# A change to a kernel

A Trainium2 kernel in Tile. Each change is traced through the code before it is run; then its result is given, and at the end why.

## The inputs

From the reference program:

~~~python
D_MODEL = 1024
BATCH = 1
SEQ = 256
DEPTH = 2
MLA_HEADS = 8
MLA_NOPE_DIM = 64
MLA_ROPE_DIM = 32
MLA_V_DIM = 64
MLA_Q_LORA = 256
MLA_KV_LORA = 128
ROPE_THETA = 10000.0
FOX_HEADS = 8
FOX_HEAD_DIM = 64
Q_BLOCK = 128
D_FF = 3584
N_EXPERTS = 8
TOP_K = 2
RMS_EPS = 1e-6
MLA_WIDTH = MLA_HEADS * MLA_V_DIM
FOX_WIDTH = FOX_HEADS * FOX_HEAD_DIM
MLA_QK_DIM = MLA_NOPE_DIM + MLA_ROPE_DIM
IN_WIDTHS = (MLA_Q_LORA, MLA_KV_LORA, MLA_ROPE_DIM, FOX_WIDTH, FOX_WIDTH, FOX_WIDTH, FOX_HEADS, D_MODEL, D_MODEL)
IN_COLS = sum(IN_WIDTHS)
N_DENSE = (DEPTH + 1) // 2
N_MOE = DEPTH // 2
kernel_name = "hybrid_mla_fox_gated_moe_adaln"
_drawn_inputs = setup_inputs
def setup_inputs(seed: int = 0) -> dict:
    key = jax.random.key(seed)
    ks = iter(jax.random.split(key, 40))
    def nrm(shape, scale):
        return jax.random.normal(next(ks), shape, jnp.float32) * scale
    def gain(shape):
        return 1.0 + nrm(shape, 0.02)
    x = nrm((BATCH, SEQ, D_MODEL), 1.0)
    c = nrm((BATCH, D_MODEL), 1.0)
    offsets = jax.random.randint(next(ks), (BATCH, 1), 0, 2048, dtype=jnp.int32)
    positions = offsets + jnp.arange(SEQ, dtype=jnp.int32)[None, :]
    return {
        "x": x,
        "c": c,
        "positions": positions,
        "ada_w": nrm((DEPTH, 2, D_MODEL, 3 * D_MODEL), 0.5 * D_MODEL ** -0.5),
        "ada_b": nrm((DEPTH, 2, 3 * D_MODEL), 0.02),
        "norm_mix_g": gain((DEPTH, D_MODEL)),
        "norm_ffn_g": gain((DEPTH, D_MODEL)),
        "w_in": nrm((DEPTH, D_MODEL, IN_COLS), D_MODEL ** -0.5),
        "b_forget": jax.random.uniform(next(ks), (DEPTH, FOX_HEADS), jnp.float32, 1.0, 4.0),
        "q_norm_g": gain((DEPTH, MLA_Q_LORA)),
        "w_uq": nrm((DEPTH, MLA_Q_LORA, MLA_HEADS * MLA_QK_DIM), MLA_Q_LORA ** -0.5),
        "kv_norm_g": gain((DEPTH, MLA_KV_LORA)),
        "w_ukv": nrm((DEPTH, MLA_KV_LORA, MLA_HEADS * (MLA_NOPE_DIM + MLA_V_DIM)), MLA_KV_LORA ** -0.5),
        "w_branch_mla": nrm((DEPTH, MLA_WIDTH, D_MODEL), MLA_WIDTH ** -0.5),
        "w_branch_fox": nrm((DEPTH, FOX_WIDTH, D_MODEL), FOX_WIDTH ** -0.5),
        "w_out": nrm((DEPTH, D_MODEL, D_MODEL), D_MODEL ** -0.5),
        "dense_w_gate": nrm((N_DENSE, D_MODEL, D_FF), D_MODEL ** -0.5),
        "dense_w_up": nrm((N_DENSE, D_MODEL, D_FF), D_MODEL ** -0.5),
        "dense_w_down": nrm((N_DENSE, D_FF, D_MODEL), D_FF ** -0.5),
        "moe_w_router": nrm((N_MOE, D_MODEL, N_EXPERTS), D_MODEL ** -0.5),
        "moe_w_gate": nrm((N_MOE, N_EXPERTS, D_MODEL, D_FF), D_MODEL ** -0.5),
        "moe_w_up": nrm((N_MOE, N_EXPERTS, D_MODEL, D_FF), D_MODEL ** -0.5),
        "moe_w_down": nrm((N_MOE, N_EXPERTS, D_FF, D_MODEL), D_FF ** -0.5),
        "final_norm_g": gain((D_MODEL,)),
    }
def setup_inputs(seed=0):
    import zlib
    import numpy as np
    out = dict(_drawn_inputs(seed))
    spreads = {}
    factors = {'norm_mix_g': 8.0,
     'norm_ffn_g': 3.563,
     'q_norm_g': 8.0,
     'kv_norm_g': 8.0,
     'final_norm_g': 2.908}
    for name, (base, spread) in spreads.items():
        noise = np.random.default_rng([zlib.crc32(name.encode()), seed]).standard_normal(out[name].shape)
        drawn = base * np.exp(spread * noise) if base else spread * noise
        out[name] = __import__('jax').numpy.asarray(drawn.astype(out[name].dtype))
    for name, factor in factors.items():
        out[name] = (out[name] * factor).astype(out[name].dtype)
    return out
~~~

## The kernel

This version passes the check below. Parts that the changes do not touch are left out, as marked.

~~~python
# ... lines 1 to 4 stand in the diff
from concourse._compat import with_exitstack
F32 = mybir.dt.float32
F32R = mybir.dt.float32r
BF16 = mybir.dt.bfloat16
I32 = mybir.dt.int32
AF = mybir.ActivationFunctionType
OP = mybir.AluOpType
AX = mybir.AxisListType
P = 128
D = 1024
KT = D // P
S = 256
NT = S // P
DEPTH = 2
# ... lines 19 to 21 left out
NE = 8
EPS = 1e-6
# ... lines 24 to 27 left out
            0.009999999776482582, 0.005623413249850273, 0.003162277629598975, 0.0017782794311642647,
            0.0010000000474974513, 0.000562341301701963, 0.0003162277571391314, 0.00017782794020604342]
C1 = 6.28125
C2 = 0.0019340515136718750
C3 = TWO_PI - C1 - C2
MAGIC = 12582912.0
# ... lines 34 to 39 stand in the diff
    if DBG is not None:
        DBG(name, ap)
class Unit:
    def __init__(self, parts, zero=None):
        self.parts = parts
        self.zero = zero
# ... lines 46 to 49 left out
def trunk(
    ctx: ExitStack,
# ... lines 52 to 57 left out
):
    nc = tc.nc
    PSUM = bass.MemoryType.PSUM
    cst = ctx.enter_context(tc.tile_pool(name="cst", bufs=1))
    wp = ctx.enter_context(tc.tile_pool(name="wp", bufs=1))
    sm = ctx.enter_context(tc.tile_pool(name="sm", bufs=2))
    ps = ctx.enter_context(tc.tile_pool(name="ps", bufs=1, space=PSUM))
    dr = ctx.enter_context(tc.tile_pool(name="dr", bufs=1, space=bass.MemoryType.DRAM))
    def pA():
        return ps.tile([P, 512], F32, tag="A", name="pA", bufs=4)
    def pB():
        return ps.tile([P, 512], F32, tag="B", name="pB", bufs=4)
    mm = nc.tensor.matmul
    act = nc.scalar.activation
# ... lines 72 to 77 stand in the diff
        def __init__(self):
            self.chunks = []
            self.items = []
            self.nd = 0
            self.ni = 0
            self.out = []
# ... lines 84 to 88 left out
            self.gates = []
        def chunk(self, loads, items):
            ch = {"loads": loads, "tile": None}
            self.chunks.append(ch)
            for k, it in enumerate(items):
                self.items.append((ch, it, k == len(items) - 1))
        def dma(self):
# ... lines 96 to 103 left out
            t = pool.tile([P, 2048], F32, tag=tag, name="raw", bufs=bufs)
            ch["tile"] = t
            for dst, src in ch["loads"]:
                nc.sync.dma_start(dst(t), src)
        def prime(self):
            for _ in range(RAW_BUFS):
                self.dma()
        def widen(self, pool, n):
# ... lines 112 to 114 left out
            for _ in range(n):
                self.dma()
        def step(self):
            with ExitStack() as order:
                for ins in self.gates:
                    order.enter_context(tc.issue_after(ins))
                self.step_()
        def step_(self):
            ch, it, last = self.items[self.ni]
# ... lines 124 to 127 left out
            else:
# ... lines 129 to 133 left out
                for dst, src in it.parts:
                    act(dst(hi), src(raw), AF.Copy)
                for dst, src in it.parts:
                    tt(dst(lo), src(raw), dst(hi), op=OP.subtract)
                self.out.append((hi, lo))
            if last:
                self.dma()
        def run_deferred(self, force=False):
            rest = []
            for n, fn in self.deferred:
                if force or n <= 0:
                    fn()
                else:
                    rest.append((n - 1, fn))
            self.deferred = rest
        def defer(self, n, fn):
# ... lines 150 to 158 stand in the diff
                take(p)
            self.held = []
        def pop(self):
            self.run_deferred()
            self.popped += 1
# ... lines 164 to 166 left out
    W = Stream()
    full = lambda n=2048: (lambda t: t[:, :n])
    grid = lambda n, k=KT, a=0, b=None: (
        lambda t: t[:, :k * n].rearrange("p (k f) -> p k f", f=n)[:, :, a:n if b is None else b])
    rows = lambda w: w.rearrange("(k p) f -> p k f", p=P)
    def chunk_ws(w, a, n=256):
        W.chunk([(grid(n, w.shape[0] // P), rows(w[:, a:a + n]))], [Unit([(full(w.shape[0] // P * n),) * 2])])
    def chunk_wm(w, a):
        for h in range(2):
            W.chunk([(grid(512, 4), rows(w[512 * h:512 * h + 512, a:a + 512]))], [Unit([(full(),) * 2])])
    def chunk_rows(w, r):
        for h in range(2):
            W.chunk([(grid(D, 2), rows(w[r + 256 * h:r + 256 * h + 256, :]))], [Unit([(full(),) * 2])])
    def chunk_in_a(l):
        chunk_ws(w_in[l], 0)
        raw_a = lambda a, b: grid(160, KT, a, b)
        raw_f = lambda t: t[:, KT * 160:KT * 168].rearrange("p (k f) -> p k f", f=8)
        dst = lambda a, b: grid(256, KT, a, b)
# ... lines 185 to 187 left out
        W.chunk([(raw_a(0, 160), rows(w_in[l][:, 256:416])), (raw_f, rows(w_in[l][:, 1952:1960]))],
                [Unit(parts, zero=dst(136, 160))])
    def chunk_lora(l):
        raw_q = lambda a, b: (lambda t: t[:, :1536].rearrange("p (k h f) -> p k h f", k=2, h=H)[:, :, :, a:b])
        dst = lambda a, b: (lambda t: t[:].rearrange("p (k h f) -> p k h f", k=2, h=H)[:, :, :, a:b])
        W.chunk([(grid(768, 2), rows(w_uq[l]))],
                [Unit([(dst(0, 96), raw_q(0, 96)), (dst(96, 112), raw_q(80, 96)), (dst(112, 128), raw_q(64, 80))])])
        W.chunk([(full(1024), w_ukv[l])],
                [Unit([(lambda t, b=b: t[:, b * 512:b * 512 + 512].rearrange("p (h f) -> p h f", f=HD),
                        grid(P, H, b * HD, b * HD + HD)) for b in range(2)])])
    def chunk_ada(l, i, j, fn):
        for h in range(2):
            W.chunk([(grid(512, 4), rows(ada_w[l, i][512 * h:512 * h + 512, j * 512:j * 512 + 512]))],
                    [Work(lambda raw, h=h: fn(raw, h))])
    xp = ctx.enter_context(tc.tile_pool(name="xp", bufs=1))
# ... lines 203 to 218 left out
    nc.gpsimd.iota(jp, pattern=[[1, P]], base=0, channel_multiplier=-1)
    ident = cst.tile([P, P], F32, name="ident")
    ts(ident, jp, 0.0, None, op0=OP.is_equal)
    ones = cst.tile([P, P], F32, name="ones")
# ... lines 223 to 236 left out
    pt = pA()
    nc.tensor.transpose(pt[:, 128:142], prm2, ident[:14, :14])
    nc.tensor.transpose(pt[:, 0:128], prm, ident)
    nc.scalar.copy(prmc2, pt[:, 128:142])
    sc = cst.tile([P, KT], F32, name="sc")
    act(sc, prmc2[:, 0:8], AF.Silu)
    nc.scalar.copy(prmc, pt[:, 0:128])
    mod = [[cst.tile([P, 24], F32, name=f"mod{l}{i}") for i in range(2)] for l in range(DEPTH)]
    gsc = [[cst.tile([P, KT], F32, name=f"gsc{l}{i}") for i in range(2)] for l in range(DEPTH)]
    gate_b = {}
    accs = {}
    def ada_acc(raw, h):
        w3 = grid(512, 4)(raw)
        if h == 0:
            accs[0] = sm.tile([P, 512], F32, tag="acc", name="acc")
        a = accs[0]
        for k in range(4):
            s_ = sc[:, 4 * h + k:4 * h + k + 1]
            if h == 0 and k == 0:
                ts(a, w3[:, k, :], s_, None, op0=OP.mult)
            else:
                stt(a, w3[:, k, :], s_, a, op0=OP.mult, op1=OP.add)
        return a
    def ada_sum(p, a, start=True):
        for b in range(4):
            mm(p[:, b:b + 1], a[:, b * P:b * P + P], ones[:, 0:1], start=start and b == 0, stop=b == 3,
               skip_group_check=True)
    def ada_cols(l, i, j, a):
        p = pA()
        ada_sum(p, a)
        ada_take(l, i, j, p)
    def ada_take(l, i, j, p):
        s = slice(4 * j, 4 * j + 4)
        pb = 24 * (2 * l + i)
        tt(mod[l][i][:, s], p[:, 0:4], prmc[:, pb + 4 * j:pb + 4 * j + 4], op=OP.add)
        if j in (2, 3):
            g0 = (96 if i == 0 else 112) + 8 * l + 4 * (j - 2)
            stt(gsc[l][i][:, 4 * (j - 2):4 * (j - 2) + 4], mod[l][i][:, s], 1.0, prmc[:, g0:g0 + 4],
                op0=OP.add, op1=OP.mult)
    def ada_first(l, i, j):
        def fn(raw, h):
            if h == 0:
                ada_acc(raw, h)
                return
# ... lines 281 to 291 stand in the diff
            a = ada_acc(raw, h)
            if h == 1 and n is None:
                W.hold(a, lambda p: ada_take(l, i, j, p), ada_sum)
            elif h == 1:
                W.defer(n, lambda: ada_cols(l, i, j, a))
        return fn
    def ada_bcast_fn(l, i, j):
        def fn(raw, h):
            a = ada_acc(raw, h)
            def take(p):
                o = (j - 4) * 512
                tt(gate_b["g"][:, o:o + 512], p, gate_b["b"][:, o:o + 512], op=OP.add)
            if h == 1:
                W.hold(a, take, lambda p, a_: mm(p, ones, a_, start=True, stop=True))
# ... lines 306 to 349 left out
    last = None
    for e in range(NE):
        for j in range(7):
# ... lines 353 to 356 left out
            last = (e, j)
# ... lines 358 to 364 left out
    pt = pB()
# ... lines 366 to 368 left out
    def rope_tables(pool):
# ... lines 370 to 372 left out
        ts(ang, kk, invc, None, op0=OP.mult)
        ts(kk, ang, 1.0 / TWO_PI, None, op0=OP.mult)
        ts(kk, kk, MAGIC, None, op0=OP.add)
        ts(kk, kk, -MAGIC, None, op0=OP.add)
        for cc in (C1, C2, C3):
            stt(ang, kk, -cc, ang, op0=OP.mult, op1=OP.add)
        ts(ang, ang, 3.1415925, -3.1415925, op0=OP.min, op1=OP.max)
        act(kk, ang, AF.Sin, scale=0.5)
        act(trig[:, 2, :], ang, AF.Sin)
        tt(kk, kk, kk, op=OP.mult)
        ts(trig[:, 0, :], kk, -2.0, 1.0, op0=OP.mult, op1=OP.add)
        ts(trig[:, 1, :], trig[:, 2, :], sgn, None, op0=OP.mult)
        nc.vector.tensor_copy(trig[64:96, 2, :], trig[64:96, 0, :])
        nc.vector.tensor_copy(trig[96:128, 2, :], trig[96:128, 1, :])
    xT = xp.tile([P, KT, S], F32, tag="xT", name="xT")
    for g in range(4):
        p = pA()
        for kk_ in range(2):
            for t in range(NT):
                k = 2 * g + kk_
                nc.tensor.transpose(p[:, kk_ * S + t * P:kk_ * S + t * P + P], xs[:, t, k * P:k * P + P], ident)
        nc.scalar.copy(xT[:, 2 * g:2 * g + 2, :], p)
# ... lines 395 to 397 left out
    class Sums:
# ... lines 399 to 402 left out
        def add(self, k):
            sq = sm.tile([P, S], F32, tag="sq", name="sq", bufs=3)
            act(sq, xT[:, k, :], AF.Square)
# ... lines 406 to 409 left out
            else:
                n = sm.tile([P, S], F32, tag="ssum", name="ssum", bufs=2)
                nc.gpsimd.tensor_tensor(n, self.t, sq, op=OP.add)
                self.t = n
        def part(self, sq, first, last):
            if first:
                self.p = pB()
# ... lines 417 to 444 stand in the diff
        v = pool.tile([P, 512], F32, tag="t1", name="rmv", bufs=1)
        r = pool.tile([P, 512], F32, tag="t0", name="rms", bufs=1)
        y = sm.tile([P, 512], F32, tag="acc", name="rmy")
        for a, b, n in spans:
            act(v[:, a:b], pss[:, a:b], AF.Identity, bias=epsc, scale=1.0 / n)
        act(r[:, :w], v[:, :w], AF.Ln)
        act(r[:, :w], r[:, :w], AF.Exp, scale=-0.5)
        tt(y[:, :w], r[:, :w], r[:, :w], op=OP.mult)
        stt(y[:, :w], y[:, :w], -0.5, v[:, :w], op0=OP.mult, op1=OP.mult)
        stt(r[:, :w], y[:, :w], 1.5, r[:, :w], op0=OP.add, op1=OP.mult)
        return r
    def modulate(l, i, pss):
        _, r = norm_of(pss, W.late_pe) if isinstance(pss, Sums) else pss
        hh = hl.tile([P, KT, S], F32R, tag="hh", name="hh")
        hL = hl.tile([P, KT, S], F32R, tag="hl", name="hL")
        for k in range(KT):
            u = sm.tile([P, S], F32, tag="u", name="u", bufs=2)
            stt(u, xT[:, k, :], gsc[l][i][:, k:k + 1], r, op0=OP.mult, op1=OP.mult)
            a = act(hh[:, k, :], u, AF.Identity, bias=mod[l][i][:, k:k + 1])
            v = stt(hL[:, k, :], u, mod[l][i][:, k:k + 1], hh[:, k, :], op0=OP.add, op1=OP.subtract)
            if k == GK:
                W.gates = [a.ins, v.ins]
        W.late_dve()
        return hh, hL
    def ws3(o, wh, wl, xh, xl, start, stop, **kw):
        mm(o, wh, xh, start=start, stop=False, **kw)
        mm(o, wh, xl, start=False, stop=False, **kw)
        mm(o, wl, xh, start=False, stop=stop, **kw)
    def wm3(o, wh, wl, xh, xl, start, stop):
        mm(o, xh, wh, start=start, stop=False)
        mm(o, xh, wl, start=False, stop=False)
        mm(o, xl, wh, start=False, stop=stop)
    def unit_ws(o, u, xh, xl, kts=KT, n=256, m0=0):
        h3 = u[0][:, :kts * n].rearrange("p (k f) -> p k f", f=n)
        l3 = u[1][:, :kts * n].rearrange("p (k f) -> p k f", f=n)
        for m in range(2):
            f = slice((m0 + m) * P, (m0 + m) * P + P)
            for k in range(kts):
                ws3(o[:, m * S:m * S + S], h3[:, k, f], l3[:, k, f], xh[:, k, :], xl[:, k, :], k == 0, k == kts - 1)
    def mixer(l, pss, router=None):
        with tc.tile_pool(name=f"me{l}", bufs=1, reuse_waits="tile") as me, \
                tc.tile_pool(name=f"mx{l}", bufs=1, reuse_waits="tile") as mx, \
                tc.tile_pool(name=f"mw{l}", bufs=2, reuse_waits="tile") as mw:
# ... lines 488 to 595 left out
            def att_s(i):
# ... lines 597 to 613 left out
                for t, (a0, a1) in enumerate(((0, 1), (1, 3))):
                    act(pr_[:, a0 * P:a1 * P], pr_[:, a0 * P:a1 * P], AF.Exp, bias=mx_[:, 2 + t:3 + t],
                        accum_out=mx_[:, 4 + t:5 + t])
# ... lines 617 to 625 left out
                pt_ = mw.tile([P, 3 * P], F32, tag="pt", name="pt", bufs=2)
# ... lines 627 to 693 left out
            for half in range(2):
                pp = []
# ... lines 696 to 710 left out
            pss = Sums((6, 7))
# ... lines 712 to 722 left out
    def dense(pss):
        with tc.tile_pool(name="ff", bufs=2, reuse_waits="tile") as fp:
            hh, hL = modulate(0, 1, pss)
            yp = [pB() for _ in range(4)]
            def down(prev, u, first, last):
                ah, al = prev
                h3 = u[0][:].rearrange("p (a f) -> p a f", f=D)
                l3 = u[1][:].rearrange("p (a f) -> p a f", f=D)
                for a in range(2):
                    for m in range(KT):
                        o = yp[m // 2][:, (m % 2) * S:(m % 2) * S + S]
                        f = slice(m * P, m * P + P)
                        ws3(o, h3[:, a, f], l3[:, a, f], ah[:, a, :], al[:, a, :],
                            first and a == 0 and m % 2 == 0, last and a == 1 and m % 2 == 1, skip_group_check=True)
            q = []
            nd = 0
            for i in range(14):
                pg, pu = pA(), pA()
                unit_ws(pg, W.pop(), hh, hL)
                sl = fp.tile([P, 512], F32, tag="sl", name="sl")
                act(sl, pg, AF.Silu)
                unit_ws(pu, W.pop(), hh, hL)
                tt(sl, sl, pu, op=OP.mult)
# ... lines 746 to 748 left out
                act(ah, sl3, AF.Copy)
                tt(al, sl3, ah, op=OP.subtract)
                q.append((ah, al))
                if (i >= 2 and i % 2 == 0) or i == 13:
                    for _ in range(2):
                        down(q.pop(0), W.pop(), nd == 0, nd == 13)
                        nd += 1
            pss2 = Sums((1, 3, 5, 7))
            for m in range(KT):
                stt(xT[:, m, :], yp[m // 2][:, (m % 2) * S:(m % 2) * S + S], mod[0][1][:, 16 + m:17 + m], xT[:, m, :],
                    op0=OP.mult, op1=OP.add)
                pss2.add(m)
            return pss2
    def moe(l, pss):
        with tc.tile_pool(name="ma", bufs=1, reuse_waits="tile") as ma, \
                tc.tile_pool(name="rx", bufs=1, reuse_waits="tile") as rx, \
# ... lines 765 to 811 stand in the diff
                oh = mv.tile([P, NT, 2 * P], F32R, tag="oh", name="oh")
                for t in range(NT):
# ... lines 814 to 837 stand in the diff
                a = e % 2
                p = pB()
                for t in range(NT):
                    mm(p[:, 0:S], oh[:, t, a * P:a * P + P], idr[:, P - t * P:P - t * P + S],
                       start=(t == 0), stop=(t == NT - 1))
                o = mv.tile([P, S], F32R, tag="oht", name="oht")
                act(o, p[:, 0:S], AF.Copy)
                OHT[e] = o
            def scatter(e, yh, yl):
                o = OHT.pop(e)
                for t in range(NT):
                    for g in range(2):
                        f = slice(g * 512, g * 512 + 512)
                        p = pB()
                        mm(p, o[:, t * P:t * P + P], yh[:, f], start=True, stop=False)
                        mm(p, o[:, t * P:t * P + P], yl[:, f], start=False, stop=True)
                        if e == 0:
                            ts(acc[:, t, f], p, comb[:, t, e:e + 1], None, op0=OP.mult)
                        else:
                            stt(acc[:, t, f], p, comb[:, t, e:e + 1], acc[:, t, f], op0=OP.mult, op1=OP.add)
            tasks = []
            Y = {}
            def proj(p, e):
                xh, xl = XG[e - e % 2]
                o = (e % 2) * P
                for half in range(2):
                    u = W.pop()
                    for k in range(4):
                        kk2 = 4 * half + k
                        wm3(p, u[0][:, k * 512:k * 512 + 512], u[1][:, k * 512:k * 512 + 512],
                            xh[:, kk2, o:o + P], xl[:, kk2, o:o + P], kk2 == 0, kk2 == KT - 1)
            def trans(a):
                p = pB()
                for k in range(4):
                    nc.tensor.transpose(p[:, k * P:k * P + P], a[:, k * P:k * P + P], ident)
                ah = mv.tile([P, 4, P], F32R, tag="ath", name="ath")
                al = mv.tile([P, 4, P], F32R, tag="atl", name="atl")
                act(ah, p, AF.Copy)
                tt(al, p[:].rearrange("p (a s) -> p a s", a=4), ah, op=OP.subtract)
                return ah, al
            def down(e, j, at):
                ah, al = at
                if j == 0:
                    Y[e] = [pB() for _ in range(2)]
                for half in range(2):
                    u = W.pop()
                    for k in range(2):
                        f = 2 * half + k
                        for g in range(2):
                            w0 = k * D + g * 512
                            wm3(Y[e][g], u[0][:, w0:w0 + 512], u[1][:, w0:w0 + 512], ah[:, f, :], al[:, f, :],
                                j == 0 and f == 0, j == 6 and f == 3)
                if j == 6:
                    yh = ma.tile([P, D], F32R, tag="yh", name="yh")
                    yl = ma.tile([P, D], F32R, tag="yl", name="yl")
                    for g in range(2):
                        f = slice(g * 512, g * 512 + 512)
                        act(yh[:, f], Y[e][g], AF.Copy)
                        tt(yl[:, f], Y[e][g], yh[:, f], op=OP.subtract)
                    Y[e] = (yh, yl)
# ... lines 898 to 906 stand in the diff
            prev = None
            for e in range(NE):
                for j in range(7):
                    pg = pA()
                    proj(pg, e)
                    at = None
# ... lines 913 to 918 stand in the diff
                    tt(sl, sl, pu, op=OP.mult)
                    if j == 6 and e % 2 == 1 and e + 1 < NE:
                        onehot(e + 1)
                        gather(e + 1)
                    if prev is not None:
                        down(prev[0], prev[1], at)
                    prev = (e, j, sl)
                    if j == 0 and e > 0:
                        onehot_t(e - 1)
                    if j == 1 and e > 0:
                        scatter(e - 1, *Y.pop(e - 1))
            at = trans(prev[2])
# ... lines 931 to 937 stand in the diff
            dbg("x2", x2)
            dbg("gb", gate_b["g"])
            fs = mo.tile([P, 4], F32, tag="fs", name="fs")
            for t in range(NT):
                tt(acc[:, t, :], acc[:, t, :], gate_b["g"], op=OP.mult)
                tt(acc[:, t, :], acc[:, t, :], x2[:, t, :], op=OP.add)
                act(x2[:, t, :], acc[:, t, :], AF.Square, accum_out=fs[:, t:t + 1])
            act(fs[:, 2:4], fs[:, 0:2], AF.Sqrt, bias=epsc, scale=1.0 / D)
            nc.vector.reciprocal(fs[:, 2:4], fs[:, 2:4])
            for t in range(NT):
                stt(acc[:, t, :], acc[:, t, :], fs[:, 2 + t:3 + t], gfin, op0=OP.mult, op1=OP.mult)
                nc.sync.dma_start(out[0, t * P:t * P + P, :], acc[:, t, :])
    rank = cst.tile([P, NT, NE], F32, name="rank")
    comb = cst.tile([P, NT, NE], F32, name="comb")
# ... lines 952 to 960 stand in the diff
    tri = cst.tile([P, P], BF16, name="tri")
    ts(tri, jp, 0.0, None, op0=OP.is_gt)
# ... lines 963 to 1013 stand in the diff
                wg = moe_w_gate[0][bass.ds(i, 1)].rearrange("o d f -> (o d) f")
                wu = moe_w_up[0][bass.ds(i, 1)].rearrange("o d f -> (o d) f")
                wd = moe_w_down[0][bass.ds(i, 1)].rearrange("o f d -> (o f) d")
                def weights(src, k):
                    t = wp.tile([P, 2048], F32, tag="raw", name="raw", bufs=RAW_BUFS)
                    nc.sync.dma_start(t[:].rearrange("p (k f) -> p k f", k=k), rows(src))
                    hi = wp.tile([P, 2048], F32R, tag="hi", name="hi", bufs=HL_BUFS)
                    lo = wp.tile([P, 2048], F32R, tag="lo", name="lo", bufs=HL_BUFS)
                    act(hi, t, AF.Copy)
                    tt(lo, t, hi, op=OP.subtract)
                    return hi, lo
                oh = mv.tile([P, NT, 2 * P], F32R, tag="oh", name="oh")
                rk = mo.tile([P, NT], F32, tag="rk", name="rk")
                ts(rk, rank[:, :, 0], float(P), None, op0=OP.subtract)
                for t in range(NT):
# ... lines 1029 to 1043 stand in the diff
                oht = mv.tile([P, S], F32R, tag="oht", name="oht")
                act(oht, p[:, 0:S], AF.Copy)
                y = [pB() for _ in range(2)]
                for j in range(7):
                    gu = []
                    for w in (wg, wu):
                        p = pA()
                        for half in range(2):
                            u = weights(w[512 * half:512 * half + 512, j * 512:j * 512 + 512], 4)
                            for k in range(4):
                                kk2 = 4 * half + k
                                wm3(p, u[0][:, k * 512:k * 512 + 512], u[1][:, k * 512:k * 512 + 512],
                                    xh[:, kk2, 0:P], xl[:, kk2, 0:P], kk2 == 0, kk2 == KT - 1)
                        gu.append(p)
                    sl = sm.tile([P, 512], F32, tag="acc", name="sl")
                    act(sl, gu[0], AF.Silu)
                    tt(sl, sl, gu[1], op=OP.mult)
                    p = pB()
                    for k in range(4):
                        nc.tensor.transpose(p[:, k * P:k * P + P], sl[:, k * P:k * P + P], ident)
                    ah = mv.tile([P, 4, P], F32R, tag="ath", name="ath")
                    al = mv.tile([P, 4, P], F32R, tag="atl", name="atl")
                    act(ah, p, AF.Copy)
                    tt(al, p[:].rearrange("p (a s) -> p a s", a=4), ah, op=OP.subtract)
                    for half in range(2):
                        r0 = j * 512 + 256 * half
                        u = weights(wd[r0:r0 + 256, :], 2)
                        for k in range(2):
                            f = 2 * half + k
                            for g in range(2):
                                w0 = k * D + g * 512
                                wm3(y[g], u[0][:, w0:w0 + 512], u[1][:, w0:w0 + 512], ah[:, f, :], al[:, f, :],
                                    j == 0 and f == 0, j == 6 and f == 3)
                yh = ma.tile([P, D], F32R, tag="yh", name="yh")
                yl = ma.tile([P, D], F32R, tag="yl", name="yl")
                for g in range(2):
                    f = slice(g * 512, g * 512 + 512)
                    act(yh[:, f], y[g], AF.Copy)
                    tt(yl[:, f], y[g], yh[:, f], op=OP.subtract)
                for t in range(NT):
                    for g in range(2):
                        f = slice(g * 512, g * 512 + 512)
                        p = pB()
                        mm(p, oht[:, t * P:t * P + P], yh[:, f], start=True, stop=False)
                        mm(p, oht[:, t * P:t * P + P], yl[:, f], start=False, stop=True)
                        stt(acc[:, t, f], p, comb[:, t, 0:1], acc[:, t, f], op0=OP.mult, op1=OP.add)
                for tab in (rank, comb):
                    mvd = mo.tile([P, NT, NE], F32, tag="mvd", name="mvd")
                    nc.vector.tensor_copy(mvd[:, :, 0:NE - 1], tab[:, :, 1:NE])
                    nc.vector.tensor_copy(tab[:, :, 0:NE - 1], mvd[:, :, 0:NE - 1])
    pss = Sums(())
    for k in range(KT):
        pss.add(k)
    pss = norm_of(pss)
    for _ in range(10):
        W.step()
    dbg("xT0", xT)
    dbg("mod00", mod[0][0][:, 0:16])
    dbg("gsc00", gsc[0][0])
    pss = mixer(0, pss)
    dbg("xT1", xT)
    pss = dense(pss)
    dbg("xT2", xT)
    rl = []
# ... lines 1108 to 1113 stand in the diff
    pss = mixer(1, pss, router)
    dbg("xT3", xT)
    hl_cm.__exit__(None, None, None)
    moe(1, pss)
_INS = ['x', 'c', 'positions', 'ada_w', 'ada_b', 'norm_mix_g', 'norm_ffn_g', 'w_in', 'b_forget', 'q_norm_g', 'w_uq',
        'kv_norm_g', 'w_ukv', 'w_branch_mla', 'w_branch_fox', 'w_out', 'dense_w_gate', 'dense_w_up', 'dense_w_down',
        'moe_w_router', 'moe_w_gate', 'moe_w_up', 'moe_w_down', 'final_norm_g']
_OUTS = [((1, 256, 1024), 'float32')]
def kernel(**inputs):
    import numpy as _np
    import concourse.bacc as _bacc
    import concourse.tile as _tile
    from concourse import mybir as _mybir
    from concourse.bass_utils import run_bass_kernel_spmd as _run
    nc = _bacc.Bacc("TRN2", target_bir_lowering=False, num_devices=1)
    arrays, args = {}, []
    for name in _INS:
        a = _np.ascontiguousarray(inputs[name])
        arrays[f"in_{name}_dram"] = a
        args.append(nc.dram_tensor(f"in_{name}_dram", a.shape, _mybir.dt.from_np(a.dtype), kind="ExternalInput").ap())
    for i, (shape, dtype) in enumerate(_OUTS):
        dt = _mybir.dt.from_np(_np.dtype(dtype))
        args.append(nc.dram_tensor(f"out_{i}_dram", shape, dt, kind="ExternalOutput").ap())
# ... lines 1137 to 1141 left out
~~~

## The check

Each version is built for the chip and then run in the instruction-level simulator with its race detector on. The run must end, and the outputs must be finite and agree with the reference within bounds. A version can fail by a data race, a semaphore race, a deadlock, NaN or inf, wrong values, a read of memory that it has not written, or a refusal by the build. The simulator fills memory that was never written with NaN and refuses most reads of bytes that still belong to an earlier tile. Tile gives a tile its slot at its first write; tiles of one tag take their slots in the order in which the code first writes them, while other ready work may be reordered; a deadlock over slots is found when the kernel is built.

## Change 1, to the kernel above

~~~diff
--- before.py
+++ after.py
@@ -1,4 +1,4 @@
-from contextlib import ExitStack
+from contextlib import ExitStack, contextmanager
 import concourse.bass as bass
 import concourse.tile as tile
 from concourse import mybir
@@ -34,6 +34,7 @@
 RAW_BUFS = 4
 RAWX_BUFS = 3
 GK = 1
+MG = 1
 HL_BUFS = 3
 DBG = None
 def dbg(name, ap):
@@ -72,6 +73,19 @@
     stt = nc.vector.scalar_tensor_tensor
     tt = nc.vector.tensor_tensor
     ts = nc.vector.tensor_scalar
+    ENG = mybir.EngineType
+    NOSYNC = mybir.DependencyInfo(mybir.DependencyClass.NoSync, mybir.DependencyReason.DATA)
+    @contextmanager
+    def in_order(*engines):
+        had = {i.name for i in nc.cur_bb.bb.instructions}
+        yield
+        last = {}
+        for i in nc.cur_bb.bb.instructions:
+            if i.name in had or i.engine not in engines:
+                continue
+            if i.engine in last:
+                tc.add_manual_dep(i, last[i.engine].name, NOSYNC, reason="in_order")
+            last[i.engine] = i
     def bcast_rows(ap, n):
         return bass.AP(tensor=ap.tensor, offset=ap.offset, ap=[[0, P]] + [list(d) for d in ap.ap][-n:])
     class Stream:
@@ -150,9 +164,9 @@
             self.deferred.append((n, fn))
         def hold(self, a, take, prod):
             self.held.append([a, take, None, prod])
-        def late_pe(self):
+        def late_pe(self, new=pA):
             for h in self.held:
-                h[2] = pA()
+                h[2] = new()
                 h[3](h[2], h[0])
         def late_dve(self):
             for a, take, p, _ in self.held:
@@ -281,11 +295,13 @@
             p = pA()
             w3 = grid(512, 4)(raw)
             for k in range(4):
-                for b in range(4):
-                    mm(p[:, b:b + 1], w3[:, k, b * P:b * P + P], sc[:, 4 + k:5 + k], start=(k == 0 and b == 0),
-                       stop=False, skip_group_check=True)
-            ada_sum(p, accs[0], start=False)
-            ada_take(l, i, j, p)
+                mm(p, sc[:, 4 + k:5 + k].to_broadcast([P, P]), w3[:, k, :], start=(k == 0), stop=False)
+            mm(p, ones, accs[0], start=False, stop=True)
+            cols = sm.tile([P, 4], F32, tag="cols", name="cols")
+            for b in range(4):
+                junk = sm.tile([P, P], F32, tag="junk", name="junk")
+                stt(junk, p[:, b * P:b * P + P], 1.0, ident, op0=OP.mult, op1=OP.mult, accum_out=cols[:, b:b + 1])
+            ada_take(l, i, j, cols)
         return fn
     def ada_fn(l, i, j, n=2):
         def fn(raw, h):
@@ -417,28 +433,34 @@
             for t in range(NT):
                 mm(self.p[:, 2 * t:2 * t + 2], sq[:, t * P:t * P + P], ones[:, 0:2], start=first and t == 0,
                    stop=last and t == NT - 1, skip_group_check=True)
-    def norm_of(sums, between=None):
+    def norm_of(sums, between=None, cols=True):
         sums.part(sums.t, not sums.direct, True)
         p = sums.p
         if between is not None:
             between()
-        v = sm.tile([P, NT], F32, tag="nv", name="nv")
-        y = sm.tile([P, NT], F32, tag="ny", name="ny")
+        v = sm.tile([P, NT, 3], F32, tag="nv", name="nv")
+        y = sm.tile([P, NT, 5], F32, tag="ny", name="ny")
         yi = sm.tile([P, NT], I32, tag="nyi", name="nyi")
-        a = sm.tile([P, NT], F32, tag="na", name="na")
-        ts(v, p[:, 0:4:2], 1.0 / D, EPS, op0=OP.mult, op1=OP.add)
-        ts(yi, v[:].bitcast(I32), 1, None, op0=OP.logical_shift_right)
-        ts(yi, yi, -1.0, float(0x5f3759df), op0=OP.mult, op1=OP.add)
-        cur = yi[:].bitcast(F32)
-        for _ in range(3):
-            tt(a, cur, cur, op=OP.mult)
-            stt(a, a, -0.5, v, op0=OP.mult, op1=OP.mult)
-            stt(y, a, 1.5, cur, op0=OP.add, op1=OP.mult)
-            cur = y
-        dg = sm.tile([P, NT * P], F32, tag="dg", name="dg", bufs=1)
-        for t in range(NT):
-            ts(dg[:, t * P:t * P + P], ident, y[:, t:t + 1], None, op0=OP.mult)
-        mm(p[:, S:2 * S], ones, dg, start=True, stop=True)
+        w = sm.tile([P, NT], F32, tag="nw", name="nw")
+        with in_order(ENG.DVE):
+            ts(v[:, :, 0], p[:, 0:4:2], 1.0 / D, EPS, op0=OP.mult, op1=OP.add)
+            ts(yi, v[:, :, 0].bitcast(I32), 1, None, op0=OP.logical_shift_right)
+            for n in (1, 2):
+                ts(v[:, :, n], v[:, :, 0], 0.25 ** n, None, op0=OP.mult)
+            ts(y[:, :, 0].bitcast(I32), yi, -1.0, float(0x5f3759df), op0=OP.mult, op1=OP.add)
+            for n in range(3):
+                for t in range(NT):
+                    c = y[:, t, n:n + 1]
+                    stt(w[:, t:t + 1], c, c, v[:, t, n:n + 1], op0=OP.mult, op1=OP.mult)
+                if n == 2:
+                    ts(y[:, :, 4], y[:, :, 2], -0.125, None, op0=OP.mult)
+                for t in range(NT):
+                    c = y[:, t, 2 * n:2 * n + 1] if n == 2 else y[:, t, n:n + 1]
+                    ts(y[:, t, n + 1:n + 2], w[:, t:t + 1], -3.0, c, op0=OP.add, op1=OP.mult)
+        y = y[:, :, 3]
+        if cols:
+            for t in range(NT):
+                mm(p[:, S + t * P:S + t * P + P], y[:, t:t + 1].to_broadcast([P, P]), ident, start=True, stop=True)
         return y, p[:, S:2 * S]
     def rms_of(pool, pss, spans):
         w = spans[-1][1]
@@ -765,47 +787,9 @@
                 tc.tile_pool(name="mo", bufs=1, reuse_waits="tile") as mo, \
                 tc.tile_pool(name="mv", bufs=2, reuse_waits="tile") as mv:
             W.widen(rx, RAWX_BUFS)
-            rc, r = norm_of(pss, W.late_pe)
-            lgs = sm.tile([P, S], F32, tag="acc", name="lgs")
-            nc.scalar.copy(lgs[0:8], rl[0][0:8, 0:S])
-            pl = pB()
-            for k in range(KT):
-                mm(pl[:, 16:24], mod[l][1][:, k:k + 1].to_broadcast([P, P]), wr[:, k, :], start=(k == 0),
-                   stop=(k == KT - 1))
-            tb = mo.tile([P, NE], F32, tag="tb", name="tb")
-            nc.vector.tensor_copy(tb, pl[:, 16:24])
-            for t in range(NT):
-                nc.tensor.transpose(pl[:, 8 * t:8 * t + 8], lgs[0:8, t * P:t * P + P], ident[:8, :8])
-            L = mo.tile([P, NT, NE], F32, tag="L", name="L")
-            for t in range(NT):
-                stt(L[:, t, :], pl[:, 8 * t:8 * t + 8], rc[:, t:t + 1], tb, op0=OP.mult, op1=OP.add)
-            routing(mo, L)
-            hT = ma.tile([P, KT, S], F32, tag="hT", name="hT")
-            for k in range(KT):
-                u = sm.tile([P, S], F32, tag="u", name="u", bufs=2)
-                stt(u, xT[:, k, :], gsc[l][1][:, k:k + 1], r, op0=OP.mult, op1=OP.mult)
-                act(hT[:, k, :], u, AF.Identity, bias=mod[l][1][:, k:k + 1])
-            W.late_dve()
+            acc = ma.tile([P, NT, D], F32, tag="acc", name="acc")
             h1 = mo.tile([P, NT, D], F32R, tag="h1", name="h1")
             h2 = mo.tile([P, NT, D], F32R, tag="h2", name="h2")
-            for t in range(NT):
-                for g in range(2):
-                    p = pA()
-                    for k in range(4):
-                        nc.tensor.transpose(p[:, k * P:k * P + P], hT[:, 4 * g + k, t * P:t * P + P], ident)
-                    o = slice(g * 512, g * 512 + 512)
-                    act(h1[:, t, o], p, AF.Copy)
-                    tt(h2[:, t, o], p, h1[:, t, o], op=OP.subtract)
-            acc = ma.tile([P, NT, D], F32, tag="hT", name="acc")
-            pp = [pB() for _ in range(2 * NT)]
-            for t in range(NT):
-                for g in range(2):
-                    for k in range(4):
-                        nc.tensor.transpose(pp[2 * t + g][:, k * P:k * P + P], xT[:, 4 * g + k, t * P:t * P + P], ident)
-            x2 = xp.tile([P, NT, D], F32, tag="xT", name="x2")
-            for t in range(NT):
-                for g in range(2):
-                    nc.scalar.copy(x2[:, t, g * 512:g * 512 + 512], pp[2 * t + g])
             XG = {}
             OHM = {}
             def onehot(e):
@@ -814,24 +798,76 @@
                     for a in range(2):
                         ts(oh[:, t, a * P:a * P + P], slot, rank[:, t, e + a:e + a + 1], None, op0=OP.is_equal)
                 OHM[e] = oh
-            def gather(e):
+            def modulated(p, xh, xl, g, n):
+                v = sm.tile([P, 2, S], F32, tag="acc", name="gv")
+                c = [(gsc[l][1][:, k:k + 1], mod[l][1][:, k:k + 1]) for k in (2 * g, 2 * g + 1)]
+                ts(v[:, 0, 0:n], p[:, 0:n], c[0][0], c[0][1], op0=OP.mult, op1=OP.add)
+                act(v[:, 1, 0:n], p[:, S:S + n], AF.Identity, scale=c[1][0], bias=c[1][1])
+                i1 = act(xh[:, 2 * g:2 * g + 2, 0:n], v[:, :, 0:n], AF.Copy)
+                i2 = tt(xl[:, 2 * g:2 * g + 2, 0:n], v[:, :, 0:n], xh[:, 2 * g:2 * g + 2, 0:n], op=OP.subtract)
+                return [i1.ins, i2.ins]
+            def gather(e, gs=range(4)):
                 oh = OHM[e]
-                xh = mv.tile([P, KT, 2 * P], F32R, tag="xh", name="xh", bufs=1)
-                xl = mv.tile([P, KT, 2 * P], F32R, tag="xl", name="xl", bufs=1)
-                XG[e] = (xh, xl)
-                for g in range(4):
+                if e not in XG:
+                    XG[e] = [mv.tile([P, KT, 2 * P], F32R, tag=n, name=n, bufs=1) for n in ("xh", "xl")]
+                xh, xl = XG[e]
+                for g in gs:
                     p = pA()
                     for a in range(2):
                         k = 2 * g + a
                         n = 0
-                        for t in range(NT):
-                            for hp in (h1, h2):
+                        for hp in (h1, h2):
+                            for t in range(NT):
                                 mm(p[:, a * S:a * S + S], hp[:, t, k * P:k * P + P], oh[:, t, :],
                                    start=(n == 0), stop=(n == 3))
                                 n += 1
-                    act(xh[:, 2 * g:2 * g + 2, :], p, AF.Copy)
-                    tt(xl[:, 2 * g:2 * g + 2, :], p[:].rearrange("p (a s) -> p a s", a=2), xh[:, 2 * g:2 * g + 2, :],
-                       op=OP.subtract)
+                    ins = modulated(p, xh, xl, g, S)
+                    if e == 0 and g == MG:
+                        W.gates = ins
+            def split1(t, g):
+                o = slice(g * 512, g * 512 + 512)
+                act(h1[:, t, o], x2[:, t, o], AF.Copy, scale=rc[:, t:t + 1])
+            def split2(t, g):
+                o = slice(g * 512, g * 512 + 512)
+                stt(h2[:, t, o], x2[:, t, o], rc[:, t:t + 1], h1[:, t, o], op0=OP.mult, op1=OP.subtract)
+            def by_tokens():
+                lgs = sm.tile([P, S], F32, tag="acc", name="lgs")
+                nc.scalar.copy(lgs[0:8], pl[0:8, 0:S])
+                for t in range(NT):
+                    nc.tensor.transpose(pt[:, 8 * t:8 * t + 8], lgs[0:8, t * P:t * P + P], ident[:8, :8])
+                pp = []
+                for g in range(2):
+                    for t in range(NT):
+                        p = pA()
+                        for k in range(4):
+                            nc.tensor.transpose(p[:, k * P:k * P + P], xT[:, 4 * g + k, t * P:t * P + P], ident)
+                        pp.append((p, t, g))
+                X2.append(xp.tile([P, NT, D], F32, tag="xT", name="x2"))
+                for p, t, g in pp:
+                    nc.scalar.copy(X2[0][:, t, g * 512:g * 512 + 512], p)
+            X2 = []
+            pl = rl[0]
+            pt = pl[:, S:S + 24]
+            L = mo.tile([P, NT, NE], F32, tag="L", name="L")
+            with in_order(ENG.PE, ENG.Activation, ENG.DVE):
+                rc, pm = norm_of(pss, by_tokens, cols=False)
+                x2 = X2[0]
+                W.late_pe(pB)
+                for t in range(NT):
+                    stt(L[:, t, :], pt[:, 8 * t:8 * t + 8], rc[:, t:t + 1], tb, op0=OP.mult, op1=OP.add)
+                for g in range(2):
+                    for t in range(NT):
+                        split1(t, g)
+                finish, weigh = routing(mo, L, pm)
+                split2(0, 0)
+                finish()
+                onehot(0)
+                split2(1, 0)
+                gather(0, (0,))
+                split2(0, 1)
+                gather(0, (1,))
+                split2(1, 1)
+                gather(0, (2, 3))
             OHT = {}
             def onehot_t(e):
                 oh = OHM[e - e % 2]
@@ -898,9 +934,6 @@
             dbg("rank", rank)
             dbg("comb", comb)
             dbg("L", L)
-            dbg("hT", hT)
-            onehot(0)
-            gather(0)
             dbg("xh", XG[0][0])
             dbg("xl", XG[0][1])
             dbg("oh", OHM[0])
@@ -913,6 +946,10 @@
                     if prev is not None:
                         at = trans(prev[2])
                     sl = sm.tile([P, 512], F32, tag="acc", name="sl")
+                    if e == 0 and j == 0:
+                        with tc.issue_after(W.gates[1]):
+                            W.late_dve()
+                            weigh()
                     act(sl, pg, AF.Silu)
                     pu = pA()
                     proj(pu, e)
@@ -931,7 +968,7 @@
             onehot_t(NE - 1)
             down(prev[0], prev[1], at)
             scatter(NE - 1, *Y.pop(NE - 1))
-            overflow(ma, mo, mv, h1, h2, acc)
+            overflow(ma, mo, mv, h1, h2, acc, modulated)
             gfin = mv.tile([P, D], F32, tag="xh", name="gfin", bufs=1)
             nc.scalar.dma_start(gfin, bcast_rows(final_norm_g, 1))
             dbg("acc", acc)
@@ -952,9 +989,10 @@
     ovf = cst.tile([1, 1], I32, name="ovf")
     slot = cst.tile([P, P], F32, name="slot")
     nc.gpsimd.iota(slot, pattern=[[1, P]], base=0, channel_multiplier=0, allow_small_or_imprecise_dtypes=True)
-    eio = cst.tile([P, NT, NE], F32, name="eio")
-    nc.gpsimd.iota(eio, pattern=[[0, NT], [1, NE]], base=0, channel_multiplier=0,
+    before = cst.tile([P, NT, NE, NE], F32, name="before")
+    nc.gpsimd.iota(before, pattern=[[0, NT], [-1, NE], [1, NE]], base=0, channel_multiplier=0,
                    allow_small_or_imprecise_dtypes=True)
+    ts(before, before, 0.0, 1.0, op0=OP.is_ge, op1=OP.add)
     idr = cst.tile([P, 3 * P], F32R, name="idr")
     nc.gpsimd.memset(idr[:].bitcast(F32), 0.0)
     nc.scalar.activation(idr[:, P:2 * P], ident, AF.Copy)
@@ -963,51 +1001,48 @@
     onb = cst.tile([P, P], BF16, name="onb")
     nc.vector.memset(onb, 1.0)
     wr = cst.tile([P, KT, NE], F32, name="wr")
+    tb = cst.tile([P, NE], F32, name="tb")
     nc.scalar.dma_start(wr, moe_w_router[0].rearrange("(k p) e -> p k e", p=P))
     gate_b["g"] = cst.tile([P, D], F32, name="gateb")
     gate_b["b"] = gate_b["g"]
     nc.scalar.dma_start(gate_b["g"], bcast_rows(ada_b[1, 1, 2 * D:3 * D], 1))
-    def routing(mo, L):
-        tag = lambda n: mo.tile([P, NT, NE], F32, tag=n, name=n)
-        m = mo.tile([P, NT, 4], F32, tag="rm", name="rm")
-        bc = lambda i: m[:, :, i:i + 1].to_broadcast([P, NT, NE])
-        red = lambda i, src, op: nc.vector.tensor_reduce(m[:, :, i:i + 1], src, axis=AX.X, op=op)
-        sel = []
-        cur = L
-        for n in range(2):
-            a, b, k = tag(f"ra{n}"), tag(f"rb{n}"), tag(f"rk{n}")
-            red(n, cur, OP.max)
-            tt(a, cur, bc(n), op=OP.is_lt)
-            stt(b, a, 100.0, eio, op0=OP.mult, op1=OP.add)
-            red(2, b, OP.min)
-            tt(k, eio, bc(2), op=OP.is_equal)
-            sel.append(k)
-            if n == 0:
-                c2 = tag("rc")
-                stt(c2, k, -3e38, L, op0=OP.mult, op1=OP.add)
-                cur = c2
-        tt(m[:, :, 2:3], m[:, :, 1:2], m[:, :, 0:1], op=OP.subtract)
-        act(m[:, :, 3:4], m[:, :, 2:3], AF.Exp)
-        ts(m[:, :, 2:3], m[:, :, 3:4], 1.0, None, op0=OP.add)
-        nc.vector.reciprocal(m[:, :, 2:3], m[:, :, 2:3])
-        tt(m[:, :, 3:4], m[:, :, 3:4], m[:, :, 2:3], op=OP.mult)
-        msk = mo.tile([P, NT, NE], BF16, tag="msk", name="msk")
-        tt(msk, sel[0], sel[1], op=OP.add)
-        p = pB()
+    def routing(mo, L, p):
+        tag = lambda n, w=NE, dt=F32: mo.tile([P, NT, w], dt, tag=n, name=n)
+        four = lambda n: mo.tile([P, NT, NE, NE], F32, tag=n, name=n)
+        gt, ge = four("rgt"), four("rge")
+        lo_ = L[:].rearrange("p t (o e) -> p t o e", o=1).to_broadcast([P, NT, NE, NE])
+        le_ = L[:].rearrange("p t (e o) -> p t e o", o=1).to_broadcast([P, NT, NE, NE])
+        tt(gt, lo_, le_, op=OP.is_gt)
+        tt(ge, lo_, le_, op=OP.is_ge)
+        tt(gt, gt, ge, op=OP.add)
+        tt(gt, gt, before, op=OP.is_ge)
+        n = tag("rn")
+        nc.vector.tensor_reduce(n, gt, axis=AX.X, op=OP.add)
+        msk = tag("msk", NE, BF16)
+        ts(msk, n, 2.0, None, op0=OP.is_lt)
         mm(p[:, 0:8], tri, msk[:, 0, :], start=True, stop=True)
         mm(p[:, 8:16], onb, msk[:, 0, :], start=True, stop=False)
         mm(p[:, 8:16], tri, msk[:, 1, :], start=False, stop=True)
         mm(p[:, 16:24], onb, msk[:, 0, :], start=True, stop=False)
         mm(p[:, 16:24], onb, msk[:, 1, :], start=False, stop=True)
-        nc.vector.tensor_reduce(m[:, 0, 0:1], p[:, 16:24], axis=AX.X, op=OP.max)
-        nc.vector.tensor_copy(ovf, m[0:1, 0, 0:1])
-        tt(comb, sel[0], bc(2), op=OP.mult)
         a = tag("rd")
-        tt(a, sel[1], bc(3), op=OP.mult)
-        tt(comb, comb, a, op=OP.add)
         ts(a, msk, -1000.0, 1000.0, op0=OP.mult, op1=OP.add)
-        tt(rank, a, p[:, 0:16].rearrange("p (t e) -> p t e", t=NT), op=OP.add)
-    def overflow(ma, mo, mv, h1, h2, acc):
+        def finish():
+            return tt(rank, a, p[:, 0:16].rearrange("p (t e) -> p t e", t=NT), op=OP.add).ins
+        def weigh():
+            m = tag("rm", 3)
+            bc = lambda i: m[:, :, i:i + 1].to_broadcast([P, NT, NE])
+            nc.vector.tensor_reduce(m[:, :, 0:1], L, axis=AX.X, op=OP.max)
+            tt(comb, L, bc(0), op=OP.subtract)
+            act(comb, comb, AF.Exp)
+            tt(comb, comb, msk, op=OP.mult)
+            nc.vector.tensor_reduce(m[:, :, 1:2], comb, axis=AX.X, op=OP.add)
+            nc.vector.reciprocal(m[:, :, 1:2], m[:, :, 1:2])
+            tt(comb, comb, bc(1), op=OP.mult)
+            nc.vector.tensor_reduce(m[:, 0, 2:3], p[:, 16:24], axis=AX.X, op=OP.max)
+            nc.vector.tensor_copy(ovf, m[0:1, 0, 2:3])
+        return finish, weigh
+    def overflow(ma, mo, mv, h1, h2, acc, modulated):
         cnt = nc.values_load(ovf[0:1, 0:1], min_val=0, max_val=S)
         with tc.If(cnt > P):
             with tc.For_i(0, NE, 1) as i:
@@ -1029,15 +1064,17 @@
                     ts(oh[:, t, 0:P], slot, rk[:, t:t + 1], None, op0=OP.is_equal)
                 xh = mv.tile([P, KT, 2 * P], F32R, tag="xh", name="xh", bufs=1)
                 xl = mv.tile([P, KT, 2 * P], F32R, tag="xl", name="xl", bufs=1)
-                for k in range(KT):
+                for g in range(4):
                     p = pB()
-                    n = 0
-                    for t in range(NT):
-                        for hp in (h1, h2):
-                            mm(p[:, 0:P], hp[:, t, k * P:k * P + P], oh[:, t, 0:P], start=(n == 0), stop=(n == 3))
-                            n += 1
-                    act(xh[:, k, 0:P], p[:, 0:P], AF.Copy)
-                    tt(xl[:, k, 0:P], p[:, 0:P], xh[:, k, 0:P], op=OP.subtract)
+                    for a in range(2):
+                        k = 2 * g + a
+                        n = 0
+                        for t in range(NT):
+                            for hp in (h1, h2):
+                                mm(p[:, a * S:a * S + P], hp[:, t, k * P:k * P + P], oh[:, t, 0:P],
+                                   start=(n == 0), stop=(n == 3))
+                                n += 1
+                    modulated(p, xh, xl, g, P)
                 p = pB()
                 for t in range(NT):
                     mm(p[:, 0:S], oh[:, t, 0:P], idr[:, P - t * P:P - t * P + S], start=(t == 0), stop=(t == NT - 1))
@@ -1108,6 +1145,10 @@
     def router(k):
         if k == 0:
             rl.append(pB())
+            for n in range(KT):
+                mm(rl[0][:, S + 16:S + 24], mod[1][1][:, n:n + 1].to_broadcast([P, P]), wr[:, n, :], start=(n == 0),
+                   stop=(n == KT - 1))
+            nc.vector.tensor_copy(tb, rl[0][:, S + 16:S + 24])
         u = sm.tile([P, S], F32, tag="u", name="u", bufs=2)
         ts(u, xT[:, k, :], gsc[1][1][:, k:k + 1], None, op0=OP.mult)
         mm(rl[0][0:8, 0:S], wr[:, k, :], u, start=(k == 0), stop=(k == KT - 1))
~~~

### Trace

1. The diff in order.
   - `MG = 1` and `in_order`, which adds NoSync edges per engine.
   - `late_pe(new=pA)`: the bank tag becomes selectable.
   - `ada_first`: wide matmuls into one A bank, then a diagonal pick into `cols` and `junk` (pool `sm`).
   - `norm_of`: `v` [P,NT,3], `y` [P,NT,5], `w`; `dg` goes; `cols` flag.
   - `moe`: `hT` goes and `acc` gets its own tag; `modulated`, `split1`, `split2`, `by_tokens`; `tb` moves to `cst`.
   - `gather` writes xh/xl through `modulated`; `weigh` and `late_dve` run in e=0, j=0.
   - `before` replaces `eio`; `routing` counts ranks.
   - `overflow` gathers by pairs; `router` computes `tb` in `rl[0]` columns 272:280.

2. `in_order` walks instructions in creation order. Each edge makes a later one follow the previous one on its engine. Can the nested use in `norm_of` close a cycle? The inner edges also point backward in creation order, so the edges alone form none. Only a slot wait on a later instruction could, which step 8 tests.

3. `ada_first`: `mm(p, sc[...].to_broadcast([P, P]), w3[:, k, :])` gives every row m the sum over partitions of sc times w3, for 512 columns of fp32, one bank. k=0 starts; the `ones` by `accs[0]` matmul adds the first half and stops. `stt(junk, p block, 1.0, ident, ..., accum_out=cols[:, b:b + 1])` keeps the diagonal, so cols[q,b] = p[q,128b+q], the old column layout. There is one PSUM input and one SBUF input. `cols` has all four columns written before `ada_take` reads 0:4. Values agree.

4. Newton chain. v0=v, v1=v/4, v2=v/16. n=0: w=y0²v, slot 1=(w-3)y0=-2y1. n=1: w=4y1²·v/4=y1²v, slot 2=(w-3)(-2y1)=4y2. n=2: w=16y2²·v/16; slot 4 = -0.125·4y2 = -0.5y2, and `2 * n` is 4, so slot 3 = (w-3)(-0.5y2) = y3. The result is `y[:, :, 3]`. Slot 4 is written before it is read. With `cols`, the broadcast-y by `ident` matmul gives y[n] in each row, columns 256:384 and 384:512. This is right for `modulate`.

5. `router(0)`: eight matmuls into `rl[0][:, 272:280]` complete before the logits group starts on `[0:8, 0:256]`. The Trainium skill's PSUM page says `first_mm` clears bits and not data, so `tb`'s source survives until the copy. Then pl[0:8] is copied to `lgs` and the transposes write columns 256:272, with the logits group already stopped. Is `mod[1][1][:, 0:8]` written by router(0)? The old code read it in `moe` before `W.late_dve()`, so it was never among the terms held for that call. Whether a deferred `ada_cols` falls between router(0) and `moe` rests on the left-out chunk order. `gsc[1][1]` is needed from router(0) as well, so its terms were already early. This stays a small open risk.

6. Routing. `before` = 2 where o>=e, else 1. gt+ge is 2, 1 or 0. Larger logits always count; ties count only for o<e. The count below 2 marks the top two with the old tie rule. `weigh`: exp(L-max)·msk over its sum gives the same weights. rank = 1000(1-msk)+prefix, as before. The prefix matmuls use pm columns 0:24, that is 256:280 of the bank, while the sums in 0:4 are complete. A `start` there clears only bits of finished groups. Each group (0:8, 8:16, 16:24) finishes before the next one starts.

7. Values of the gather. h1+h2 = x·rc by token; `modulated` applies gsc per partition k and adds mod. For gathered tokens this equals x·gsc·r+mod. Empty slots hold mod instead of 0, and the all-zero one-hot columns drop them in `scatter`. Group g handles k=2g and 2g+1, matching `p[:, 0:n]` and `p[:, S:S + n]`. gather(0,(0,1)) uses h columns 0:512: k=0..3 need split g=0 for both tokens, yet `split2(0, 1)` stands before gather (1,). It concerns columns 512:1024 only, so this is harmless. g=2,3 run after `split2(1, 1)`. All of h1 is written before the gathers. The overflow version writes `0:P` of all eight k, and reads only those.

8. Slots. PSUM A: `by_tokens` takes four `pA`, all written before x2's first write; x2 waits for xT's last readers, the same transposes, and then the copies free the four banks. No fifth A bank is needed in between. PSUM B: `rl[0]` and the sums bank live, plus one per held term. Two held terms make four, which fits; the next `pB` comes in `trans(prev[2])` at j=1, after `late_dve` and `weigh` released the banks. Pool `sm`, tag "acc", bufs 2: `lgs` is now first written before `W.late_pe(pB)`, where the old code had `late_pe` first. If two held `a` tiles occupied both slots, `lgs` would wait for matmuls that `in_order` puts behind its own transposes: a cycle. With one held, the second slot serves `lgs`. The number held is set by left-out lines, so printed code does not show a cycle. The later `v` tiles come after `late_pe`.

9. New x2 readers: `split1` reads x2 on ScalarE with scale `rc`, an SBUF [P,1]; `split2` reads it on VectorE. Both follow the copies under Tile's tracking. No engine gets an illegal memory: the GpSimd work added is an iota into SBUF.

10. Gates: `W.gates = ins` is set at e=0, g=1, inside gather. Then `issue_after(W.gates[1])` names the VectorE subtract, created earlier. `comb` is written in `weigh` before scatter(0) at e=1, and `ovf` before `overflow`. gateb's terms are written before the final multiply.

11. Space: `hT`'s 8 KiB slot was already `acc`'s. `before`, `rgt` and `rge` add 1.5 KiB and `junk` 1 KiB; `dg` removes 1 KiB, and so do the old routing tags in part. Growth is small.

12. Weighing: arithmetic, banks and tile lifetimes close. The riskiest new access is `lgs` on tag "acc" ahead of `late_pe`; its closing needs at most one held accumulator, which the printed lines leave open. A second, lesser doubt is `mod[1][1]` at router(0). No certain fault was found, so the forecast is a pass, with deadlock as the main alternative.

Verdict before the run: it passes the check (chance of passing: 69 in 100).

### Result

The version deadlocked.

~~~text
DeadlockException: Deadlock detected!
Tile raw_7546 (needed by I-7547, InstDMACopy from kernel.py::121) is waiting for a slot of tag 'rawx' of pool 'rx' (bufs=3); all of that tag's slots are held by raw_7294, raw_7296, raw_7298.
Tile raw_7457 (needed by I-7458, InstDMACopy from kernel.py::121) is waiting for a slot of tag 'raw' (without tag= or offset=, a tile's tag is its name) of pool 'wp' (bufs=4); all of that tag's slots are held by raw_6990, raw_7069, raw_7140, raw_7211.
Tile lgs_7306 (needed by I-7307, InstTensorCopy from kernel.py::835) is waiting for a slot of tag 'acc' of pool 'sm' (bufs=2); all of that tag's slots are held by acc_6069, acc_6248.
If the tiles on a line above must be live at the same time, raise bufs= for their tag or give some of them another tag.
  line 1178, in kernel: with _tile.TileContext(nc) as tc:
~~~

## Trying a fix

Step 8 names this cycle. `acc_6069` and `acc_6248`, both held, fill `acc` (bufs=2), so `lgs_7306` waits at line 835 for the matmuls that `in_order` puts behind its transposes. The `raw` and `rawx` waits likely follow. Tag `u`, its readers already past, gives a slot.

~~~diff
--- before.py
+++ after.py
@@ -832,5 +832,5 @@
                 stt(h2[:, t, o], x2[:, t, o], rc[:, t:t + 1], h1[:, t, o], op0=OP.mult, op1=OP.subtract)
             def by_tokens():
-                lgs = sm.tile([P, S], F32, tag="acc", name="lgs")
+                lgs = sm.tile([P, S], F32, tag="u", name="lgs", bufs=2)
                 nc.scalar.copy(lgs[0:8], pl[0:8, 0:S])
                 for t in range(NT):
~~~

`lgs` now waits only for an earlier router `u`, whose matmul precedes the `pl` copy, and `W.late_pe(pB)` can then free both accumulators before the `gv` tiles. The shape [P, S] and bufs=2 match tag `u`, so no space is added. Two held banks, `rl[0]` and the sums bank fill the four B slots until `weigh`, exactly enough. Remaining risks are a hidden wait of the raw tiles and `mod[1][1]` at `router(0)`; a pass is likelier. Chance of passing: 80 in 100.

The patched version passed the check.

The pass confirms that taking `lgs` off 'acc' lets the build order everything; the patched version was not run on a chip. The lines that queue the two tiles for `W.hold` are left out; the message gives their name, `acc`, which in the printed lines only `ada_acc` gives to a tile of pool `sm`. The patch cures the fault and keeps the whole change. The forecast's "until `weigh`" is false for `rl[0]`: its last readers are the `stt` calls into `L`. No other printed place needs mending.

## Why change 1 failed

The rule that decides the case is that a slot wait must not point at an instruction which the added edges place behind the waiting tile's own first write or behind anything that must follow that write, such as its readers. It comes from the `add_manual_dep` edges in the code, together with the rule that a tile gets its slot at its first write. Before the change, `W.late_pe` ran as `between`, so the held matmuls were created before `lgs`, and no such edge stood between them.

On a chip. The build stops while the instructions are being ordered, so no program exists and nothing reaches a chip.

The trace in hindsight. Step 8 set the cycle aside by leaving the number of held terms open. Step 12 then said that "tile lifetimes close", although the same step made that depend on at most one held accumulator.

The printed code pointed to two terms. `take` in `ada_bcast_fn` fills only 512 columns, at `o = (j - 4) * 512`. `gate_b["g"]` is [P, D] with D 1024, so it needs two accumulators, and each goes through `W.hold`. Step 8 itself allowed for "Two held terms" when it counted PSUM banks, yet left that number open for the two slots of 'acc'. The printed lines do not fix when each term is queued, but they made two the count to test.

The lesser doubt, `mod[1][1]` read at `router(0)`, stands unchanged in the patched version, and that version passed. The arithmetic checked in steps 3, 4 and 6 holds on recount.

To carry over. When a change pins creation order on an engine and also moves the instructions that release a tag's slots, list the tiles still live on each tag at that point. Check that no new tile of a full tag is needed by an instruction now ordered before the releasing one.
